# Transformer block: adaLN modulation, differential and latent attention, routed experts

A Trainium2 kernel in Tile, and a series of changes to it. Each change is traced through the code, then its result is given.

The kernel normalises and modulates the input, projects it with weights split into high and low parts, and writes most of the q, k and v heads to DRAM tensors such as `qk_d` and `vd_d`. While it projects, `ada_pieces` computes modulation columns in pieces of 256 and `ada_close` stores them in `ada_d`. An attention loop reloads these heads through `load_head`, then the output projection, second norm, routing and expert stages follow, with `row` reading the modulation back from `ada_d`. TensorE accumulates in PSUM, ScalarE and VectorE evacuate and split, GpSimd gathers and scatters expert rows, and the Sync queue carries most loads and stores. Tile derives every semaphore from the tile accesses, and each tag's buffer count decides when a new tile may take an earlier tile's slot.

## The inputs

The reference program's inputs, by name, type and shape:

~~~text
x: float32 [1, 1024, 1024]
c: float32 [1, 1024]
w_ada: float32 [1, 1024, 6144]
b_ada: float32 [1, 6144]
norm1_g: float32 [1, 1024]
w_in: float32 [1, 1024, 2112]
q_a_norm_g: float32 [1, 256]
w_q_up: float32 [1, 256, 768]
kv_a_norm_g: float32 [1, 256]
w_kv_up: float32 [1, 256, 1024]
lambda_q1: float32 [1, 64]
lambda_k1: float32 [1, 64]
lambda_q2: float32 [1, 64]
lambda_k2: float32 [1, 64]
subln_g: float32 [1, 128]
w_out: float32 [1, 1024, 1024]
norm2_g: float32 [1, 1024]
w_router_group: float32 [1, 1024, 4]
b_router_group: float32 [1, 4]
w_router_expert: float32 [1, 1024, 32]
b_router_expert: float32 [1, 32]
w_expert_gate: float32 [1, 32, 1024, 512]
w_expert_up: float32 [1, 32, 1024, 512]
w_expert_down: float32 [1, 32, 512, 1024]
final_norm_g: float32 [1024]
~~~

## The kernel

This version passes the check below. Parts that the changes do not touch are left out, as marked.

~~~python
import math
from contextlib import ExitStack
import concourse.bass as bass
import concourse.tile as tile
from concourse import mybir
from concourse.masks import make_identity
from concourse._compat import with_exitstack
F32 = mybir.dt.float32
F32R = mybir.dt.float32r
BF16 = mybir.dt.bfloat16
I32 = mybir.dt.int32
AF = mybir.ActivationFunctionType
ALU = mybir.AluOpType
AX = mybir.AxisListType
PSUM = bass.MemoryType.PSUM
DRAM = bass.MemoryType.DRAM
EPS = 1e-6
D = 1024
S = 1024
NT = 8
NE = 32
DE = 512
C = 96
MSC = 192 ** -0.5
DSC = 64 ** -0.5
P1 = 1
PF = 6
ON_POOL = (0, 3)
LAG = 2
T0, T1, T2, T3, TN = 0, 0, 1, 2, 3
SP0, SP1, GU0, NW, NX0 = 2, 3, 13, 14, 4
NX = 2
# ... lines 33 to 40 left out
):
    nc = tc.nc
    V, A, G, T, Y = nc.vector, nc.scalar, nc.gpsimd, nc.tensor, nc.sync
    dbg = dbg or {}
    def f32(ap):
        return ap.bitcast(F32)
    def bcast_rows(src, n, cols):
        return bass.AP(tensor=src.tensor, offset=src.offset, ap=[[0, n], [1, cols]])
    def mm3(ps, ahi, alo, bhi, blo, first, last):
        T.matmul(ps, ahi, bhi, start=first, stop=False)
        T.matmul(ps, ahi, blo, start=False, stop=False)
        T.matmul(ps, alo, bhi, start=False, stop=last)
    consts = ctx.enter_context(tc.tile_pool(name="consts", bufs=1, side="right"))
    dram = ctx.enter_context(tc.tile_pool(name="dram", bufs=1, space=DRAM))
    ident = consts.tile([128, 128], F32, name="ident")
    make_identity(nc, ident)
    ones = consts.tile([128, 128], F32, name="ones")
    V.memset(ones, 1.0)
    epsc = consts.tile([128, 1], F32, name="epsc")
    V.memset(epsc, EPS)
    colsb = consts.tile([128, 72], F32, name="colsb")
    a1 = consts.tile([128, 8], F32, name="a1")
    b1 = consts.tile([128, 8], F32, name="b1")
    nlam = consts.tile([128, 1], F32, name="nlam")
    kpes = ExitStack()
    kpep = kpes.enter_context(tc.tile_pool(name="kpe", bufs=1, side="right"))
    K1pe = kpep.tile([128, S], F32R, name="K1pe")
    KLpe = kpep.tile([64, S], F32R, name="KLpe")
    ada_d = dram.tile([1, 6 * D], F32, name="ada_d")
    qk_d = dram.tile([4, 5, 128, S], F32R, name="qk_d")
    vd_d = dram.tile([4, 128, NT, 2, 128], F32R, name="vd_d")
    mq_d = dram.tile([4, 5, 128, S], F32R, name="mq_d")
    vm_d = dram.tile([4, 128, NT, 2, 128], F32R, name="vm_d")
    mix_d = dram.tile([NT, 128, 8, 2, 128], F32R, name="mix_d")
    h2_d = dram.tile([S, D], F32, name="h2_d")
    x2_d = dram.tile([S, D], F32, name="x2_d")
    NR = -(-S // C)
    wts = consts.tile([128, NT, 2], F32, name="wts")
    pos = consts.tile([128, NT, 2], F32, name="pos")
    cnt = consts.tile([128, NE], F32, name="cnt")
    BIG = 4096
    xr = x[0].rearrange("(t p) d -> p t d", p=128)
    wi = w_in[0].rearrange("(k p) n -> p k n", p=128)
    RT = dict(reuse_waits="tile")
    cTs, hTs, s1 = ExitStack(), ExitStack(), ExitStack()
    ps1 = s1.enter_context(tc.tile_pool(name="s1ps", bufs=1, space=PSUM, **RT))
    sx = s1.enter_context(tc.tile_pool(name="s1x", bufs=1, side="right"))
    hTp = hTs.enter_context(tc.tile_pool(name="hT", bufs=1))
    wps = ExitStack()
    wp = wps.enter_context(tc.tile_pool(name="w1", bufs=3, side="right", **RT))
    cosb = sx.tile([128, NT, 32], F32, name="cosb")
    sinb = sx.tile([128, NT, 2, 32], F32, name="sinb")
    hThi = hTp.tile([128, 8, S], F32R, name="hThi")
    hTlo = hTp.tile([128, 8, S], F32R, name="hTlo")
    def store(dst, src):
        Y.dma_start(f32(dst), f32(src))
    def w_tiles():
        return (wp.tile([128, 4, 512], F32, name="wraw", tag="wraw", bufs=2),
                wp.tile([128, 4, 512], F32R, name="whi", tag="whi"),
                wp.tile([128, 4, 512], F32R, name="wlo", tag="wlo"))
    def split_w(tiles, src, ks, width):
        raw, hi, lo = (w[:, ks, :width] for w in tiles)
        Y.dma_start(raw, src)
        A.copy(hi, raw)
        V.tensor_sub(lo, raw, f32(hi))
    wa = w_ada[0].rearrange("(p k) n -> p k n", k=8)
    def ada_load(pool, n, bufs):
        w = pool.tile([128, 8, 256], F32, name="adaw", tag="adaw", bufs=bufs)
        Y.dma_start(w, wa[:, :, n * 256:(n + 1) * 256])
        return w
    def ada_sum(pool, w, eng, bufs=4):
        acc = pool.tile([128, 256], F32, name="adaacc", tag="adaacc", bufs=bufs)
        if eng is V:
            V.tensor_scalar(acc, w[:, 0], sc[:, 0:1], None, op0=ALU.mult)
            for k in range(1, 8):
                V.scalar_tensor_tensor(acc, w[:, k], sc[:, k:k + 1], acc, op0=ALU.mult, op1=ALU.add)
        else:
            for k in range(8):
                A.activation(w[:, k], w[:, k], AF.Copy, scale=sc[:, k:k + 1])
# ... lines 120 to 122 left out
        return acc
    def in_proj(t, width, w, ps, ds=range(8)):
        for d in ds:
            hi, lo = w[d // 4][1:]
            mm3(ps, hThi[:, d, t * 128:(t + 1) * 128], hTlo[:, d, t * 128:(t + 1) * 128],
                hi[:, d % 4, :width], lo[:, d % 4, :width], d == 0, d == 7)
    w_ahead = {}
    def in_w(col, width):
        if col in w_ahead:
            return w_ahead[col]
        w = [w_tiles() for _ in range(2)]
        for j in range(2):
            split_w(w[j], wi[:, 4 * j:4 * j + 4, col:col + width], slice(0, 4), width)
        w_ahead[col] = w
        return w
    def rope(pool, ps, m, t, o):
        t1 = pool.tile([128, m, 2, 32], F32, name="rt1", tag="rt1")
        t2 = pool.tile([128, m, 2, 32], F32, name="rt2", tag="rt2")
        cb = cosb[:, t][:, None, None, :].to_broadcast([128, m, 2, 32])
        V.tensor_mul(t1, ps, cb)
        for h in range(2):
            V.tensor_mul(t2[:, :, h], ps[:, :, 1 - h],
                         sinb[:, t, h][:, None, :].to_broadcast([128, m, 32]))
        ov = o.rearrange("p m c (h d) -> p m c h d", h=2)
        V.tensor_add(ov[:, :, 0], t1, t2)
        A.copy(ov[:, :, 1], ov[:, :, 0])
    def flip(tiles):
        ptr = ps1.tile([128, 512], F32, name="ptr", tag="tr", bufs=2)
        for i, tl in enumerate(tiles):
            T.transpose(ptr[:, i * 128:(i + 1) * 128], tl, ident)
        return ptr
    def split_q(hi, lo, src, src_lo, hi_lo, scale):
        A.activation(hi, src, AF.Copy, scale=scale)
        V.scalar_tensor_tensor(lo, src_lo, scale, f32(hi_lo), op0=ALU.mult, op1=ALU.subtract)
    def split_v(pool, pz, dst, t):
        vs = pool.tile([128, 2, 512], F32R, name="vs", tag="vs", bufs=2)
        A.copy(vs[:, 0], pz)
        V.tensor_sub(vs[:, 1], pz, f32(vs[:, 0]))
        for l in range(2):
            Y.dma_start(f32(dst[:, :, t, l].rearrange("h p d -> p h d")),
                        f32(vs[:, l].rearrange("p (h d) -> p h d", h=4)))
    def zps():
        return ps1.tile([128, 512], F32, name="pz", tag="z", bufs=4)
    def mps():
        return ps1.tile([128, 512], F32, name="pmi", tag="mi", bufs=2)
    sc = consts.tile([128, 8], F32, name="sc")
    with tc.tile_pool(name="s1a", bufs=2, **RT) as sa, tc.tile_pool(name="s1r", bufs=1, **RT) as sr:
        cc = sr.tile([128, 8], F32, name="cc")
        Y.dma_start(cc, c[0].rearrange("(p k) -> p k", k=8))
        A.activation(sc, cc, AF.Silu)
        rows = sr.tile([72, 128], F32, name="rows")
# ... lines 174 to 182 left out
        def load_x(t):
            xt = sa.tile([128, D], F32, name="xt", tag="xt", bufs=8)
            Y.dma_start(xt, xr[:, t])
            return xt
        def norm_x(xt, on_act):
            st = sa.tile([128, 4], F32, name="st", tag="st", bufs=4)
            A.activation(hThi[:, 6:8, 512:], xt.rearrange("p (a b) -> p a b", a=2), AF.Square, accum_out=st[:, 0:1])
            A.activation(st[:, 1:2], st[:, 0:1], AF.Sqrt, bias=epsc, scale=1.0 / D)
            V.reciprocal(st[:, 2:3], st[:, 1:2])
            if on_act:
                A.activation(xt, xt, AF.Copy, scale=st[:, 2:3])
            else:
                V.tensor_scalar(xt, xt, st[:, 2:3], None, op0=ALU.mult)
        def flip_x(xs, j, half):
            hs = slice(half * 512, half * 512 + 512)
            ptr = flip([xt[:, j * 128:(j + 1) * 128] for xt in xs])
            hf = sa.tile([128, 512], F32, name="hf", tag="hf", bufs=2)
            A.activation(hThi[:, j, hs], ptr, AF.Identity, bias=b1[:, j:j + 1], scale=a1[:, j:j + 1])
            V.tensor_scalar(hf, ptr, a1[:, j:j + 1], b1[:, j:j + 1], op0=ALU.mult, op1=ALU.add)
            V.tensor_sub(hTlo[:, j, hs], hf, f32(hThi[:, j, hs]))
        wq0 = [w_tiles() for _ in range(2)]
        zs = [zps() for t in range(4)]
        adas = [ada_load(sa, 0, 3), ada_load(sa, 4, 3)]
        xs = [load_x(t) for t in range(4)]
        for xt in xs:
            norm_x(xt, False)
        xs2 = []
        t8 = sr.tile([128, 8], F32, name="t8")
        for i in range(4):
            qs = slice(2 * i, 2 * i + 2)
            if i:
                adas = [ada_load(sa, i, 3), ada_load(sa, 4 + i, 3)]
            split_w(wq0[i // 2], wi[:, 2 * i:2 * i + 2, 576:1088], slice(2 * (i % 2), 2 * (i % 2) + 2), 512)
            pab = mps()
            for s, w in enumerate(adas):
                if i == 0 and s == 0:
# ... lines 219 to 222 left out
                    continue
                acc = ada_sum(sa, w, V if s else G, 2)
                for j in range(2):
                    T.matmul(pab[:, 2 * s + j:2 * s + j + 1], acc[:, j * 128:(j + 1) * 128], ones[:, 0:1],
# ... lines 227 to 229 left out
            V.scalar_tensor_tensor(a1[:, qs], t8[:, qs], 1.0, colsb[:, 48 + 2 * i:50 + 2 * i],
                                   op0=ALU.add, op1=ALU.mult)
            for j in range(2 * i, 2 * i + 2):
                flip_x(xs, j, 0)
            for t in range(4):
                in_proj(t, 512, wq0, zs[t], range(2 * i, 2 * i + 2))
            xs2.append(load_x(4 + i))
            norm_x(xs2[i], True)
        Y.dma_start(cosb, cos_t.rearrange("(t p) d -> p t d", p=128))
        Y.dma_start(sinb[:, :, 1], sin_t.rearrange("(t p) d -> p t d", p=128))
        V.tensor_scalar(sinb[:, :, 0], sinb[:, :, 1], -1.0, None, op0=ALU.mult)
        for j in range(8):
            flip_x(xs2, j, 1)
        lr = sr.tile([1, 4, 64], F32, name="lr")
        for i, l in enumerate((lambda_q1, lambda_k1, lambda_q2, lambda_k2)):
            Y.dma_start(lr[:, i], l)
        lw = sr.tile([1, 2, 64], F32, name="lw")
        ls = sr.tile([1, 4], F32, name="ls")
        V.tensor_mul(lw, lr[:, 0::2], lr[:, 1::2])
        V.reduce_sum(ls[:, 0:2], lw, axis=AX.X)
        A.activation(ls[:, 2:4], ls[:, 0:2], AF.Exp)
        V.tensor_scalar(ls[:, 0:1], ls[:, 2:3], -1.0, -LAM0, op0=ALU.mult, op1=ALU.add)
        V.tensor_add(ls[:, 1:2], ls[:, 0:1], ls[:, 3:4])
        plam = mps()
# ... lines 254 to 256 left out
    ap = aps.enter_context(tc.tile_pool(name="s1m", bufs=2, side="right", **RT))
    ada_next, ada_open = [8], []
    def ada_piece(eng):
        n = ada_next[0]
        ada_next[0] += 1
        ada_open.append((n, ada_sum(ap, ada_load(ap, n, 2), eng)))
        ada_close(2)
    ADA = ("", "G", "GVV", "GVV", "VG", "VG", "VG", "VG", "V", "", "", "")
    def ada_pieces(place):
        for e in ADA[place]:
            ada_piece(V if e == "V" else G)
    def ada_close(left):
        while len(ada_open) > left:
            n, acc = ada_open.pop(0)
            pr = mps()
            T.matmul(pr[0:1, :256], ones[:, 0:1], acc, start=True, stop=True)
            br = ap.tile([1, 256], F32, name="br", tag="br")
            cs = slice(n * 256, n * 256 + 256)
            Y.dma_start(br, b_ada[:, cs])
            V.tensor_add(br, pr[0:1, :256], br)
            Y.dma_start(ada_d[:, cs], br)
    with tc.tile_pool(name="s1b", bufs=2, **RT) as sb:
        for which in range(2):
            w = in_w(1088, 512) if which else wq0
            for half in range(2):
                if half:
                    in_w(1600 if which else 1088, 512)
                rps = []
                hs = slice(half * 512, half * 512 + 512)
                for t in range(4 * half, 4 * half + 4):
                    if which == half == 0:
                        pz = zs[t]
                    else:
                        pz = zps()
                        in_proj(t, 512, w, pz)
                    rp = sb.tile([128, 8, 2, 64], F32, name="rp", tag="rp", bufs=5)
                    rope(sb, pz.rearrange("p (m h d) -> p m h d", m=8, h=2), 8, t, rp)
                    rps.append(rp)
                for h in range(4):
                    if which:
                        kl = sb.tile([128, 512], F32R, name="kl", tag="stg", bufs=6)
                    for i in range(2):
                        ptr = flip([rp[:, 2 * h + i].rearrange("p c d -> p (c d)") for rp in rps])
                        st = sb.tile([128, 512], F32R, name="stg", tag="stg", bufs=6)
                        if which:
                            A.copy(st, ptr)
                            r = slice(64 * i, 64 * i + 64)
                            V.tensor_sub(kl[r], ptr[r], f32(st[r]))
                            store(qk_d[h, 2 + i, :, hs], st)
                        else:
                            r = slice(64, 128) if i == 0 else slice(0, 64)
                            split_q(st, st[r], ptr, ptr[r], st[r], DSC)
                            store(qk_d[h, i, :, hs], st)
                    if which:
                        store(qk_d[h, 4, :, hs], kl)
                ada_pieces(2 * which + half)
    wr = consts.tile([128, 8, 36], F32, name="wr")
    brt = consts.tile([128, 36], F32, name="brt")
# ... lines 315 to 318 left out
    iot = consts.tile([128, 48], F32, name="iot")
# ... lines 320 to 323 left out
    lowt = consts.tile([128, 128], BF16, name="lowt")
    onesb = consts.tile([128, 128], BF16, name="onesb")
# ... lines 326 to 328 left out
    with tc.tile_pool(name="s1c", bufs=2, **RT) as sb:
        w = in_w(1600, 512)
        for t in range(NT):
            if t == 4:
                in_w(0, 256)
            pz = zps()
            in_proj(t, 512, w, pz)
            split_v(sb, pz, vd_d, t)
            ada_pieces(4 + t)
        ada_close(0)
    aps.close()
    cTp = cTs.enter_context(tc.tile_pool(name="cT", bufs=1, side="right", **RT))
    cThi = cTp.tile([128, 4, S], F32R, name="cThi")
    cTlo = cTp.tile([128, 4, S], F32R, name="cTlo")
    def load_up(wt, n):
        raw, hi, lo = (w.rearrange("p k n -> p (k n)")[:, :2 * n].rearrange("p (k n) -> p k n", k=2) for w in w_tiles())
        Y.dma_start(raw, wt[0].rearrange("(k p) n -> p k n", p=128))
        A.copy(hi, raw)
        V.tensor_sub(lo, raw, f32(hi))
        return hi, lo
    with tc.tile_pool(name="s1d", bufs=2, **RT) as sb:
        for g in range(2):
            width = 320 if g else 256
            w = in_w(256 * g, width)
            for half in range(2):
                if half:
                    if g:
                        up_w = [load_up(w_q_up, 768), load_up(w_kv_up, 1024)]
                    else:
                        in_w(256, 320)
                cns, rps = [], []
                hs = slice(half * 512, half * 512 + 512)
                for t in range(4 * half, 4 * half + 4):
                    pz = zps()
                    in_proj(t, width, w, pz[:, :width])
                    cn = sb.tile([128, 256], F32, name="cn", tag="cn", bufs=6)
                    junk = sb.tile([128, 256], F32, name="junk2", tag="junk2", bufs=1)
                    st = sb.tile([128, 4], F32, name="st2", tag="st2", bufs=4)
                    A.activation(junk, pz[:, :256], AF.Square, accum_out=st[:, 0:1])
                    A.activation(st[:, 1:2], st[:, 0:1], AF.Sqrt, bias=epsc, scale=1.0 / 256)
                    V.reciprocal(st[:, 2:3], st[:, 1:2])
                    V.tensor_scalar(cn, pz[:, :256], st[:, 2:3], None, op0=ALU.mult)
                    cns.append(cn)
                    if g:
                        rp = sb.tile([128, 1, 2, 64], F32, name="rpk", tag="rpk", bufs=5)
                        rope(sb, pz[:, 256:320].rearrange("p (m h d) -> p m h d", m=1, h=2), 1, t, rp)
                        rps.append(rp)
                for j in range(2):
                    jj = 2 * g + j
                    ptr = flip([cn[:, j * 128:j * 128 + 128] for cn in cns])
                    gcol = colsb[:, 56 + jj:57 + jj]
                    A.activation(cThi[:, jj, hs], ptr, AF.Copy, scale=gcol)
                    V.scalar_tensor_tensor(cTlo[:, jj, hs], ptr, gcol, f32(cThi[:, jj, hs]),
                                           op0=ALU.mult, op1=ALU.subtract)
                if g:
                    ptr = flip([rp[:, 0].rearrange("p c d -> p (c d)") for rp in rps])
                    A.copy(K1pe[:, hs], ptr)
                    V.tensor_sub(KLpe[:, hs], ptr[0:64], f32(K1pe[0:64, hs]))
    qw, kw = up_w
    hTs.close()
    NA, NB = 13, 10
    ring_a = ctx.enter_context(tc.tile_pool(name="ring_a", bufs=NA, **RT))
    def tile_a(dtype=F32R, n=1024):
        return ring_a.tile([128, n], dtype, name="ra", tag="ra")
    heads = {}
    def load_head(kind, h, part):
        if h >= 4:
            return
        src, v = (mq_d, vm_d) if kind == "m" else (qk_d, vd_d)
        order = (0, 2, 3, 1, 4) if kind == "m" else (0, 2, 4, 1, 3)
        if part == 0:
            heads[kind, h] = [[None] * 5, None]
        tl = heads[kind, h][0]
        if part == 2:
            vt = vp.tile([128, NT, 2, 128], F32R, name="vt", tag="vt")
            heads[kind, h][1] = vt
            Y.dma_start(f32(vt), f32(v[h]))
            return
        for i in order[:NA - 10] if part == 0 else order[NA - 10:]:
            q = tile_a()
            Y.dma_start(f32(q), f32(src[h, i]))
            tl[i] = q
    with tc.tile_pool(name="s1e", bufs=2, **RT) as sb:
# ... lines 412 to 414 left out
        def to_m(h, i, hs):
            if h == 0:
                return heads["m", 0][0][i][:, hs], lambda: None
            st = sb.tile([128, 512], F32R, name="stg", tag="stg", bufs=6)
            return st, lambda: store(mq_d[h, i, :, hs], st)
# ... lines 420 to 437 left out
        for half in range(2):
            hs = slice(half * 512, half * 512 + 512)
            rps = []
            for t in range(4 * half, 4 * half + 4):
# ... lines 442 to 445 left out
                rp = sb.tile([128, 4, 2, 64], F32, name="rpq", tag="rpq", bufs=6)
# ... lines 447 to 472 left out
    ps2 = s2.enter_context(tc.tile_pool(name="s2ps", bufs=2, space=PSUM, **RT))
    ring_b = ctx.enter_context(tc.tile_pool(name="ring_b", bufs=NB, **RT))
    def tile_b(dtype, *shape):
        return ring_b.tile([128, *shape], dtype, name="rb", tag="rb")
    vps = ExitStack()
    vp = vps.enter_context(tc.tile_pool(name="vp", bufs=2, **RT))
    ep = s2.enter_context(tc.tile_pool(name="ep", bufs=5, **RT))
    sm = s2.enter_context(tc.tile_pool(name="sm", bufs=2, **RT))
    def scores(ps, parts, n):
        ns = slice(512 * n, 512 * n + 512)
        for i, (l, r) in enumerate(parts):
            T.matmul(ps[:, ns], l, r[:, ns], start=i == 0, stop=i == len(parts) - 1)
    s2s = ExitStack()
    pss2 = s2s.enter_context(tc.tile_pool(name="s2s", bufs=2, space=PSUM, side="right", **RT))
    def s_tile():
        return pss2.tile([128, S], F32, name="s", tag="s")
    DOWN = 2.0 ** -40
    subg = consts.tile([128, 1], F32, name="subg")
    V.tensor_scalar(subg, colsb[:, 60:61], (1.0 - LAM0) * DOWN, None, op0=ALU.mult)
    mhalf = consts.tile([128, 4], F32, name="mhalf")
    V.memset(mhalf, -0.5)
    def neg_max(ps):
        mx = sm.tile([128, 1], F32, name="mx", tag="mx", bufs=6)
        V.reduce_max(mx, ps, axis=AX.X, negate=True)
        return mx
    def expo(ps, nb, z):
        e = ep.tile([128, S], F32, name="e", tag="e")
        A.activation(e, ps, AF.Exp, bias=nb, scale=1.0, accum_out=z)
        return e
    def flip_pt(e, pt, qi, b):
        ptr = ps2.tile([128, 512], F32, name="ptr2", tag="tr")
        for i in range(4):
            T.transpose(ptr[:, i * 128:(i + 1) * 128], e[:, (4 * b + i) * 128:(4 * b + i + 1) * 128], ident)
        q = slice(qi * 128, qi * 128 + 128)
        src = ptr.rearrange("p (k q) -> p k q", k=4)
        hi, lo = pt[b]
        A.copy(hi[:, :, q], src)
        return lambda: V.tensor_sub(lo[:, :, q], src, f32(hi[:, :, q]))
    work, outs = [], []
    def pv(n):
        for _ in range(min(n, len(work))):
            f, k = work.pop(0)
            f(k)
    def queue_pv(vt, pt, done):
        box = []
        def step(k):
            if k == 0:
                box.append(ps2.tile([128, 512], F32, name="po", tag="pv"))
            po = box[0]
            hi, lo = pt[k // 4]
            mm3(po, vt[:, k, 0], vt[:, k, 1], hi[:, k % 4], lo[:, k % 4], k == 0, k == 7)
            if k == 7:
                outs.append(done(po))
        work.extend((step, k) for k in range(8))
    def put_mix(po, h, cch):
        kept = h == KEPT and cch == 0
        o = (vp if kept else sm).tile([128, 2, 512], F32R, name="om", tag="om", bufs=2 - kept)
        if kept:
            own.append(o)
        A.copy(o[:, 0], po)
        V.tensor_sub(o[:, 1], po, f32(o[:, 0]))
        for l in range(0 if kept else 2):
            Y.dma_start(f32(mix_d[4 * cch:4 * cch + 4, :, h, l].rearrange("t p q -> p t q")),
                        f32(o[:, l].rearrange("p (t q) -> p t q", t=4)))
    KEPT, own = 3, []
    def mla_out(po, h, cch):
        yield 0
        put_mix(po, h, cch)
    def diff_out(po, h, cch):
        yield 0
        ysb = sm.tile([128, 512], F32, name="ysb", tag="ysb", bufs=1)
        A.copy(ysb, po)
        sq = sm.tile([128, 512], F32, name="sq", tag="sq", bufs=1)
# ... lines 546 to 548 left out
        pss = ps2.tile([128, 512], F32, name="pss", tag="tr")
        for i in range(4):
            T.matmul(pss[:, i:i + 1], sq[:, i * 128:(i + 1) * 128], ones[:, 0:1], start=True, stop=True)
        r = sm.tile([128, 5, 4], F32, name="r", tag="r")
# ... lines 553 to 563 left out
        prb = ps2.tile([128, 512], F32, name="prb", tag="tr")
# ... lines 565 to 571 left out
    def hook(place):
        if place == 0:
            active.extend([g, next(g)] for g in outs)
            outs.clear()
        for a in list(active):
            if a[1] == place:
                a[1] = next(a[0], None)
                if a[1] is None:
                    active.remove(a)
    pts = {}
    def pt_of(kind, u):
        if u % 4 == 0:
            pts[kind] = [[tile_b(F32R, 4, 512) for _ in range(2)] for _ in range(2)]
        return pts[kind]
    def chunk_done(kind, u):
        if u % 4 == 3:
            h, cch = u // 8, u // 4 % 2
            queue_pv(heads[kind, h][1], pts[kind],
                     lambda po: (mla_out if kind == "m" else diff_out)(po, h, cch))
    OFF = 2
# ... lines 592 to 598 left out
    def load_wo(n):
        for k in range(len(wo_raw), len(wo_raw) + n):
            wo_raw.append(tile_a(F32))
            Y.dma_start(wo_raw[k], wo[:, k])
    def split_wo():
        hi, lo = (tile_b(F32R, 2, 1024) for _ in range(2))
        for i in range(2):
            raw = wo_raw[2 * len(WO) + i]
            A.copy(hi[:, i], raw)
            V.tensor_sub(lo[:, i], raw, f32(hi[:, i]))
        WO.append((hi, lo))
    em = ed = half_d = None
    for n in range(32 + OFF + 1):
        u, n = n, n - OFF
        is_m, is_d = 0 <= n < 32, u < 32
        if is_m:
# ... lines 615 to 617 left out
            zm = sm.tile([128, 2], F32, name="z", tag="z", bufs=6)
# ... lines 619 to 649 left out
        if is_d:
# ... lines 651 to 653 left out
            zd = sm.tile([128, 4], F32, name="zd", tag="zd", bufs=6)
# ... lines 655 to 704 left out
    pmp = s3.enter_context(tc.tile_pool(name="s3pm", bufs=4, space=PSUM, side="right", **RT))
    mixt, pms, xt3, x2s, sts, h2s, hTs3 = ({} for _ in range(7))
    def load_x(t):
        xt3[t] = tile_a(F32)
        Y.dma_start(xt3[t], xr[:, t])
    def load_mix(t):
        mixt[t] = vp.tile([128, NT, 2, 128], F32R, name="vt", tag="vt")
        if t < 4:
            for ks in (slice(0, KEPT), slice(KEPT + 1, 8)):
                Y.dma_start(f32(mixt[t][:, ks]), f32(mix_d[t, :, ks]))
        else:
            Y.dma_start(f32(mixt[t]), f32(mix_d[t]))
    def out_proj(t, ks, n):
        if (t, n) not in pms:
            pms[t, n] = pmp.tile([128, 512], F32, name="pm", tag="pm")
# ... lines 720 to 756 left out
    rx = ctx.enter_context(tc.tile_pool(name="rx", bufs=NX0, side="right", **RT))
    xbp = ctx.enter_context(tc.tile_pool(name="xbp", bufs=1, side="right"))
    tg = xbp.tile([C, NE], I32, name="tg")
    wt = xbp.tile([C, NE], F32, name="wt")
    tok = xbp.tile([128, NT], F32, name="tok")
    G.iota(tok, pattern=[[128, NT]], base=-BIG, channel_multiplier=1, allow_small_or_imprecise_dtypes=True)
    halves = xbp.tile([128, 2 * NT, 2], F32, name="halves")
# ... lines 764 to 766 left out
    iot_s = xbp.tile([128, C], F32, name="iot_s")
    G.iota(iot_s, pattern=[[1, C]], base=0, channel_multiplier=0, allow_small_or_imprecise_dtypes=True)
    xbufs = []
    def x_buf(pool):
        xbufs.append(pool.tile([C, D], F32, name="xb%d" % len(xbufs)))
        G.memset(xbufs[-1], 0.0)
    def gather(xb, gi):
        G.indirect_dma_start(out=xb, out_offset=None, in_=h2_d,
                             in_offset=bass.IndirectOffsetOnAxis(ap=gi, axis=0),
                             bounds_check=S - 1, oob_is_err=False)
    ps3 = s3.enter_context(tc.tile_pool(name="s3ps", bufs=2, space=PSUM, **RT))
    rc = s3.enter_context(tc.tile_pool(name="rc", bufs=1, **RT))
    sp = s3.enter_context(tc.tile_pool(name="sp", bufs=1, **RT))
    def row(off, r):
        Y.dma_start(r, ada_d[:, off:off + D].to_broadcast(list(r.shape)))
        return r
    def residual(t, n):
        if n == 0:
            x2s[t] = tile_a(F32)
            sts[t] = sp.tile([128, 8], F32, name="st3", tag="st3", bufs=3)
# ... lines 787 to 807 left out
    def flip_h2(t):
        hTs3[t] = tile_a(F32).rearrange("p (k q) -> p k q", k=8)
        for b in range(2):
            ptr = ps3.tile([128, 512], F32, name="ptr3", tag="tr")
            for i in range(4):
                j = 4 * b + i
                T.transpose(ptr[:, i * 128:(i + 1) * 128], h2s[t][:, j * 128:(j + 1) * 128], ident)
            A.copy(hTs3[t][:, 4 * b:4 * b + 4], ptr.rearrange("p (k q) -> p k q", k=4))
    def logits(t):
        pl = ps3.tile([128, 512], F32, name="pl", tag="rt")
        for j in range(8):
            T.matmul(pl[:, 0:36], hTs3[t][:, j], wr[:, j], start=j == 0, stop=j == 7)
        V.tensor_add(LG[:, t], pl[:, 0:36], brt)
    def small(shape, name):
        return sp.tile([128] + shape, F32, name=name, tag=name)
    def top_hot(o, m, v, d):
        n, w = v.shape[1:]
        V.reduce_max(m, v, axis=AX.X)
        k = small([NA, 8], "fk")[:, :n, :w]
        kk = small([NA], "fm")[:, :n]
        V.tensor_tensor(k, v, m[:, :, None].to_broadcast([128, n, w]), op=ALU.is_equal)
        V.tensor_mul(k, k, d[:, None, :].to_broadcast([128, n, w]))
        V.reduce_max(kk, k, axis=AX.X)
        V.tensor_tensor(o, k, kk[:, :, None].to_broadcast([128, n, w]), op=ALU.is_equal)
    def choose(ts):
# ... lines 833 to 840 left out
        for k in range(2):
            o = small([NA, 8], "o%d" % k)[:, :n]
            top_hot(o, M2[:, k, ts], es, d8)
            if k == 0:
                V.scalar_tensor_tensor(es, o, -3.0e38, es, op0=ALU.mult, op1=ALU.add)
            V.tensor_mul(OH[:, ts, k].rearrange("p t (g e) -> p t g e", g=4), ogb,
                         o[:, :, None, :].to_broadcast([128, n, 4, 8]))
        V.tensor_add(OB[:, ts], OH[:, ts, 0], OH[:, ts, 1])
    def rank(ts):
        pc = ps3.tile([128, 512], F32, name="pc", tag="rt")
        for i, t in enumerate(range(ts.start, ts.stop)):
            before = [OB[:, u] for u in range(ts.start, t)] + ([obs] if ts.start else [])
            o = pc[:, i * NE:(i + 1) * NE]
            T.matmul(o, lowt, OB[:, t], start=True, stop=not before)
            for j, b in enumerate(before):
                T.matmul(o, onesb, b, start=False, stop=j == len(before) - 1)
        if ts.start:
            for j, b in enumerate([obs] + [OB[:, u] for u in range(ts.start, ts.stop)]):
                T.matmul(pc[:, (NT - NA) * NE:(NT - NA + 1) * NE], onesb, b, start=j == 0, stop=j == NT - NA)
        return pc
    def spread(o, vals, ts, eng):
        m, n = 2 * (ts.stop - ts.start), vals.shape[2]
        oh = OH[:, ts].rearrange("p t k e -> p (t k) e")
        eng.tensor_mul(o.rearrange("p a (b c) -> p a b c", c=NE), oh[:, :, None, :].to_broadcast([128, m, n, NE]),
                       vals[:, :, :, None].to_broadcast([128, m, n, NE]))
    def place(ts, pc):
        n = ts.stop - ts.start
        oc = small([NA, 2, NE], "oc")[:, :n]
        V.tensor_mul(oc, OH[:, ts], pc[:, 0:n * NE].rearrange("p (t e) -> p t e", e=NE)[:, :, None, :]
                     .to_broadcast([128, n, 2, NE]))
        V.reduce_sum(RK[:, ts], oc, axis=AX.X)
        m = 2 * n
        V.tensor_tensor(AT[ts.start], iot_s[:, None, :].to_broadcast([128, m, C]),
                        RK[:, ts].rearrange("p t k -> p (t k)")[:, :, None].to_broadcast([128, m, C]), op=ALU.is_equal)
    def table(ps, vals, ts):
        at, v, t0 = AT[ts.start], vals[ts.start], ts.start
        n = v.shape[2]
        for i in range(2 * (ts.stop - t0)):
            T.matmul(ps[:C, 0:n], at[:, i], v[:, i],
                     start=t0 + i == 0, stop=2 * t0 + i == 2 * NT - 1)
    def soften(ts):
        n = ts.stop - ts.start
        V.tensor_sub(GE[:, ts], LG[:, ts, 0:4], GM[:, ts, None].to_broadcast([128, n, 4]))
        V.tensor_sub(EM[:, ts], M2[:, 1, ts], M2[:, 0, ts])
        A.activation(GE[:, ts], GE[:, ts], AF.Exp)
        A.activation(EM[:, ts], EM[:, ts], AF.Exp)
    def weigh(ts, eng):
        n = ts.stop - ts.start
        ge, em, gs = GE[:, ts], EM[:, ts], small([NA], "gs")[:, :n]
        V.reduce_sum(gs, ge, axis=AX.X)
        V.scalar_tensor_tensor(gs, em, 1.0, gs, op0=ALU.add, op1=ALU.mult)
        V.reciprocal(wts[:, ts, 0], gs)
        V.tensor_mul(wts[:, ts, 1], wts[:, ts, 0], em)
        w3 = sp.tile([128, 2 * NA, 3], BF16, name="w3", tag="w3", bufs=2)[:, :2 * n]
# ... lines 895 to 902 left out
    def keep_pos(ts):
        n = ts.stop - ts.start
        oc = small([NA, 2, NE], "oc")[:, :n]
        V.tensor_mul(oc, OH[:, ts], i32[:, None, None, :].to_broadcast([128, n, 2, NE]))
        V.reduce_sum(pos[:, ts], oc, axis=AX.X)
        V.scalar_tensor_tensor(pos[:, ts], RK[:, ts], float(NE), pos[:, ts], op0=ALU.mult, op1=ALU.add)
    NA = 5
    LG = rc.tile([128, NT, 36], F32, name="LG")
    GM = rc.tile([128, NT], F32, name="GM")
    M2 = rc.tile([128, 2, NT], F32, name="M2")
    GE = rc.tile([128, NT, 4], F32, name="GE")
    EM = rc.tile([128, NT], F32, name="EM")
    OH = rc.tile([128, NT, 2, NE], F32, name="OH")
    OB = rc.tile([128, NT, NE], BF16, name="OB")
    obs = rc.tile([128, NE], BF16, name="obs")
    RK = rc.tile([128, NT, 2], F32, name="RK")
    def pair_tile(w):
        r = tile_a(BF16, 2048)[:, 0:2 * NT * w].rearrange("p (a b) -> p a b", b=w)
        return {0: r[:, 0:2 * NA], NA: r[:, 2 * NA:]}
    gate1 = row(2 * D, rc.tile([128, D], F32, name="gate1"))
    B2 = row(3 * D, rc.tile([128, D], F32, name="B2"))
    G2 = row(4 * D, rc.tile([128, D], F32, name="G2"))
    n2 = tile_a(F32)
    Y.dma_start(n2, norm2_g.to_broadcast([128, D]))
    load_x(1)
    order, raws, used = [], {}, set()
# ... lines 929 to 933 left out
    def load_w(n, eng=Y):
        while len(raws) < min(n, 6 * NE):
            k = len(raws)
            kind, e, i = order[k]
            r = tile_b(F32, 4, 512) if k % NW >= NX0 else rx.tile([128, 4, 512], F32, name="rx", tag="rx")
            raws[kind, e, i] = r
            eng.dma_start(r, (wg, wu)[i // 2][e, :, 4 * (i % 2):4 * (i % 2) + 4] if kind == "g" else
                          wd[e, :, :, 512 * i:512 * i + 512])
    def load_free(key):
        used.add(key)
        while NW <= len(raws) < 6 * NE:
            k = len(raws)
            ahead = min(NW, max(WL, NW - (k - K0) // KS))
            if order[k - ahead] not in used:
                break
            load_w(k + 1, A if ahead < NW else Y)
    def split_e(raw, half):
        hi, lo = (tile_a().rearrange("p (k f) -> p k f", k=2) for _ in range(2))
        A.copy(hi, raw[:, 2 * half:2 * half + 2])
        V.tensor_sub(lo, raw[:, 2 * half:2 * half + 2], f32(hi))
        return hi, lo
    LEAD, LEAD1, ES = 5, 3, 28
    splits = []
    def split_to(n):
        while len(splits) < min(n, 8 * NE):
            e, ch = divmod(len(splits), 8)
            key = "g", e, ch // 2
            if key not in raws:
                break
            splits.append(split_e(raws[key], ch % 2))
            if ch % 2:
                load_free(key)
    tA, tB = slice(0, NA), slice(NA, NT)
    for t in range(NT + 1):
        if t == 0:
# ... lines 969 to 977 left out
        if t == NT:
            load_w(GU0)
            split_to(SP0)
            weigh(tA, G)
        flips = [0, 1] if t == 2 else [t - 1] if t > 2 else []
        for u in flips:
            flip_h2(u)
# ... lines 985 to 987 left out
        if t == 0:
            residual(t, 0)
            V.scalar_tensor_tensor(G2, G2, 1.0, n2, op0=ALU.add, op1=ALU.mult)
        if t == NA + 1:
            choose(tA)
            EI, EW, AT = (pair_tile(w) for w in (2 * NE, 3 * NE, C))
# ... lines 994 to 1000 left out
        if t + 2 < NT:
            load_mix(t + 2)
            load_x(t + 2)
        if t < 5:
            load_w((1, 2, 3, 5, 6)[t])
# ... lines 1006 to 1013 left out
    pid, pwt = (pmp.tile([128, 512], F32, name="pt3", tag="pm") for _ in range(2))
# ... lines 1015 to 1022 left out
    tgf = sp.tile([C, NE], F32, name="tgf", tag="tgf")
# ... lines 1024 to 1047 left out
    ps4 = s4.enter_context(tc.tile_pool(name="s4ps", bufs=2, space=PSUM, **RT))
    xp = s4.enter_context(tc.tile_pool(name="xp", bufs=1, **RT))
    mp = s4.enter_context(tc.tile_pool(name="mp", bufs=2, **RT))
    for i in range(NX):
        x_buf(xp)
    gate2 = row(5 * D, xp.tile([C, D], F32, name="gate2"))
    NBM = 24
    thr = xp.tile([128, NR - 1], F32, name="thr")
    io = xp.tile([128, NBM], F32, name="io")
    inc2 = xp.tile([128, 2, NE], F32, name="inc")
    ei = xp.tile([128, 3, NBM], F32, name="ei")
    eii = xp.tile([128, 2, NBM], I32, name="eii")
    blk = xp.tile([128, 1], F32, name="blk")
    st = xp.tile([128, NT, 4], F32, name="st5")
    tlast = xp.tile([C, 1], F32, name="tlast")
# ... lines 1063 to 1087 left out
    def raw_w(src):
        r = tile_b(F32, 4, 512)
        Y.dma_start(r, src)
        return r
    def scatter(y, si):
        G.indirect_dma_start(out=x2_d, out_offset=bass.IndirectOffsetOnAxis(ap=si, axis=0),
                             in_=y, in_offset=None, bounds_check=S - 1, oob_is_err=False, compute_op=ALU.add)
    def flip4(src, b):
        ptr = ps4.tile([128, 512], F32, name="ptr4", tag="tr")[:, 0:4 * C]
        for i in range(4):
            j = 4 * b + i
            T.transpose(ptr[:, i * C:(i + 1) * C], src[:, j * 128:(j + 1) * 128], ident[:C, :C])
        return ptr
    def glu_gate(pg):
        sg = mp.tile([C, DE], F32, name="sg", tag="sg", bufs=1)
        A.activation(sg, pg, AF.Silu)
        return sg
    def glu_up(sg, pu):
        V.tensor_mul(sg, sg, pu)
        return sg
    def hidden_T(hm):
        ptr = flip4(hm, 0)
        hT = mp.tile([128, 4, C], F32, name="hmT", tag="hmT")
        V.tensor_copy(hT.rearrange("p a b -> p (a b)"), ptr)
        return hT
    def down(hT, w, y, n, wcol):
        e, w = (w, raws["d", w, n]) if isinstance(w, int) else (None, w)
        pd = ps4.tile([128, 512], F32, name="pd", tag="pd")[:C]
        for k in range(4):
            T.matmul(pd, hT[:, k], w[:, k], start=k == 0, stop=k == 3)
        ns = slice(n * 512, n * 512 + 512)
        V.scalar_tensor_tensor(y[:, ns], pd, wcol, gate2[:, ns], op0=ALU.mult, op1=ALU.mult)
        load_free(("d", e, n))
    def y_tile():
        return mp.tile([C, D], F32, name="y4", tag="y4")
    def half_ps(name, rows=C):
        return ps4.tile([128, DE], F32, name=name, tag=name)[:rows]
    def x_in(e):
        if e < NE:
            gather(xbufs[e % NX], tg[:, e:e + 1])
    def x_T(xb):
        xT = mp.tile([128, 2, 8, C], F32R, name="xT", tag="xT")
        for b in range(2):
            ptr = flip4(xb, b)
            o = [xT[:, l, 4 * b:4 * b + 4].rearrange("p a b -> p (a b)") for l in range(2)]
            A.copy(o[0], ptr)
            V.tensor_sub(o[1], ptr, f32(o[0]))
        return xT
    def chunk(ps, xT, e, ch):
        split_to(8 * e + ch + 1 + (LEAD if e < ES else LEAD1))
        hi, lo = splits[8 * e + ch]
        for k2 in range(2):
            k = 2 * (ch % 4) + k2
            mm3(ps, xT[:, 0, k], xT[:, 1, k], hi[:, k2], lo[:, k2], k == 0, k == 7)
# ... lines 1142 to 1188 left out
    yl = [mp.tile([C, D], F32R, name="yl", tag="xT") for _ in range(2)]
# ... lines 1190 to 1194 left out
    def add_last(t):
        for n in range(2):
            ps = half_ps(("pg", "pu")[n], 128)
            ns = slice(n * 512, n * 512 + 512)
            for i in range(2):
                T.matmul(ps, lastp[:, t * 128:(t + 1) * 128], yl[i][:, ns], start=i == 0, stop=i == 1)
            V.tensor_add(xs[t][:, ns], xs[t][:, ns], ps)
    def square(t):
        mos[t] = tile_b(F32, 2, D)[:, 0]
        A.activation(mos[t], xs[t], AF.Square, accum_out=st[:, t, 0:1])
        A.activation(st[:, t, 2:3], st[:, t, 0:1], AF.Sqrt, bias=epsc, scale=1.0 / D)
    def final(t):
        V.reciprocal(st[:, t, 3:4], st[:, t, 2:3])
        mo = mos[t]
        if t in ON_POOL:
            A.activation(mo, xs[t], AF.Copy, scale=st[:, t, 3:4])
            G.tensor_mul(mo, mo, fg)
        else:
            V.scalar_tensor_tensor(mo, xs[t], st[:, t, 3:4], fg, op0=ALU.mult, op1=ALU.mult)
        Y.dma_start(ov[:, t], mo)
# ... lines 1215 to 1225 left out
    with tc.For_i(0, nb, 1) as i:
        er = Y.value_load(eii[0:1, 0, bass.ds(i, 1)], min_val=0, max_val=NE - 1)
        cr = mp.tile([128, NBM + 2], F32, name="cr", tag="cr")
# ... lines 1229 to 1232 left out
        ptw = ps4.tile([128, 512], F32, name="ptw", tag="tr")[:C]
        V.tensor_scalar(ats, iot_s, float(NE), cr[:, NBM:NBM + 1], op0=ALU.mult, op1=ALU.add)
        for j in range(2 * NT):
            t, k = divmod(j, 2)
            oa, tw = (mp.tile([128, w], F32, name=n, tag=n) for w, n in ((C, "oa"), (2, "tw")))
# ... lines 1238 to 1241 left out
        iv = mp.tile([C, 1], I32, name="iv", tag="iv")
# ... lines 1243 to 1272 left out
_INS = ['x', 'c', 'w_ada', 'b_ada', 'norm1_g', 'w_in', 'q_a_norm_g', 'w_q_up', 'kv_a_norm_g', 'w_kv_up',
# ... lines 1274 to 1276 left out
def _rope_tables():
    import numpy as np
    inv = (10000.0 ** (-np.arange(0, 64, 2, dtype=np.float32) / np.float32(64))).astype(np.float32)
    ang = (np.arange(S, dtype=np.float32)[:, None] * inv[None, :]).astype(np.float32)
    return {"cos_t": np.cos(ang).astype(np.float32), "sin_t": np.sin(ang).astype(np.float32)}
def kernel(**inputs):
# ... lines 1283 to 1290 left out
    for name, a in named:
        arrays[f"in_{name}_dram"] = a
        args[name] = nc.dram_tensor(f"in_{name}_dram", a.shape, _mybir.dt.from_np(a.dtype), kind="ExternalInput").ap()
    args["out"] = nc.dram_tensor("out_0_dram", (1, S, D), F32, kind="ExternalOutput").ap()
# ... lines 1295 to 1299 left out
~~~

## The check

Each version is built for the chip and then run in the instruction-level simulator with its race detector on. The run must end, and the outputs must be finite and agree with the reference within bounds. A version can fail by a data race (a PSUM bank conflict among them), a semaphore race, a deadlock, NaN or inf, wrong values, a read of memory that it has not written, or a refusal by the build. The simulator fills memory that was never written with NaN and refuses most reads of bytes that still belong to an earlier tile. Tile gives a tile its slot at its first write; tiles of one tag take their slots in the order in which the code first writes them, while other ready work may be reordered; a deadlock over slots is found when the kernel is built.

## Change 1, to the kernel above

~~~diff
--- before.py
+++ after.py
@@ -127,17 +127,14 @@
             mm3(ps, hThi[:, d, t * 128:(t + 1) * 128], hTlo[:, d, t * 128:(t + 1) * 128],
                 hi[:, d % 4, :width], lo[:, d % 4, :width], d == 0, d == 7)
     w_ahead = {}
-    def in_w(col, width):
-        if col in w_ahead:
-            return w_ahead[col]
-        w = [w_tiles() for _ in range(2)]
-        for j in range(2):
+    def in_w(col, width, parts=2):
+        w = w_ahead.setdefault(col, [])
+        for j in range(len(w), parts):
+            w.append(w_tiles())
             split_w(w[j], wi[:, 4 * j:4 * j + 4, col:col + width], slice(0, 4), width)
-        w_ahead[col] = w
         return w
-    def rope(pool, ps, m, t, o):
-        t1 = pool.tile([128, m, 2, 32], F32, name="rt1", tag="rt1")
-        t2 = pool.tile([128, m, 2, 32], F32, name="rt2", tag="rt2")
+    def rope(pool, ps, m, t, o, tmp=None):
+        t1, t2 = tmp or [pool.tile([128, m, 2, 32], F32, name=n, tag=n) for n in ("rt1", "rt2")]
         cb = cosb[:, t][:, None, None, :].to_broadcast([128, m, 2, 32])
         V.tensor_mul(t1, ps, cb)
         for h in range(2):
~~~

The change lets `in_w` build a column's weight tiles in parts and resume from `w_ahead`, and lets `rope` take its two temporaries from the caller. Two things are to be checked: whether every `in_w` call returns two filled parts in a slot order that the `wraw`, `whi` and `wlo` buffers can serve, and whether `t1` and `t2` remain distinct tiles of the shapes `rope` writes.

Every printed `in_w` call passes two arguments, so `parts` is 2. A column's first call finds an empty list and runs j = 0 and 1. A later call finds length 2, loops over nothing and returns the same list. First writes come in the order raw, hi, lo of part 0, then of part 1, which is the kernel's order too, so no column waits for other tiles than it did there. `whi` and `wlo` have three buffers each. With both parts of `wq0` held, part 0 of column 1088 takes the third, and part 1 waits for `wq0[0]`, last read by `in_proj` for tokens 4 to 7. Those matmuls need no weight of column 1088, so the wait ends. `wraw` has two buffers, each freed by its part's `A.copy` and `V.tensor_sub`.

The printed `rope` calls pass five arguments, so `tmp` is `None` and the list is built. It makes two tiles of shape `[128, m, 2, 32]` under the tags `rt1` and `rt2`, which share no slot. `t1` is filled by one multiply and `t2` by the two over `h`, before `V.tensor_add` reads both.

Verdict: it passes the check.

Result: the version passed the check.

## Change 2, on top of change 1

~~~diff
--- before.py
+++ after.py
@@ -24,6 +24,7 @@
 MSC = 192 ** -0.5
 DSC = 64 ** -0.5
 P1 = 1
+W1, W2, TQ = 2, 7, 0
 PF = 6
 ON_POOL = (0, 3)
 LAG = 2
@@ -162,6 +163,11 @@
         return ps1.tile([128, 512], F32, name="pz", tag="z", bufs=4)
     def mps():
         return ps1.tile([128, 512], F32, name="pmi", tag="mi", bufs=2)
+    def turn_q(rps, h, i, st, hs):
+        ptr = flip([rp[:, 2 * h + i].rearrange("p c d -> p (c d)") for rp in rps])
+        r = slice(64, 128) if i == 0 else slice(0, 64)
+        split_q(st, st[r], ptr, ptr[r], st[r], DSC)
+        store(qk_d[h, i, :, hs], st)
     sc = consts.tile([128, 8], F32, name="sc")
     with tc.tile_pool(name="s1a", bufs=2, **RT) as sa, tc.tile_pool(name="s1r", bufs=1, **RT) as sr:
         cc = sr.tile([128, 8], F32, name="cc")
@@ -179,7 +185,8 @@
         V.tensor_copy(colsb, pcol[:, 0:72])
         def load_x(t):
             xt = sa.tile([128, D], F32, name="xt", tag="xt", bufs=8)
-            Y.dma_start(xt, xr[:, t])
+            if t is not None:
+                Y.dma_start(xt, xr[:, t])
             return xt
         def norm_x(xt, on_act):
             st = sa.tile([128, 4], F32, name="st", tag="st", bufs=4)
@@ -235,8 +242,41 @@
         Y.dma_start(cosb, cos_t.rearrange("(t p) d -> p t d", p=128))
         Y.dma_start(sinb[:, :, 1], sin_t.rearrange("(t p) d -> p t d", p=128))
         V.tensor_scalar(sinb[:, :, 0], sinb[:, :, 1], -1.0, None, op0=ALU.mult)
-        for j in range(8):
-            flip_x(xs2, j, 1)
+        def adaw():
+            return sa.tile([128, 8, 256], F32, name="adaw", tag="adaw", bufs=3)
+        def rope_q(pz, t, rp):
+            tmp = adaw()
+            rope(None, pz.rearrange("p (m h d) -> p m h d", m=8, h=2), 8, t, rp,
+                 [tmp[:, 2 * k:2 * k + 2].rearrange("p a (b c d) -> p (a b) c d", c=2, d=32) for k in range(2)])
+        def turn_half(rps, h, hs):
+            stg = sa.tile([128, 2, 512], F32R, name="xt", tag="xt", bufs=8)
+            for c in range(2):
+                turn_q(rps, h, c, stg[:, c], hs)
+        rps, at, zs2 = [], [0] * 4, []
+        for i in range(4):
+            rps.append(load_x(None).rearrange("p (m c d) -> p m c d", m=8, c=2))
+            rope_q(zs[i], i, rps[i])
+            zs[i] = None
+            for j in range(2 * i, 2 * i + 2):
+                flip_x(xs2, j, 1)
+            if i == 2:
+                in_w(1088, 512, 1)
+            zs2.append(zps())
+            if i == 3:
+                in_proj(7, 512, wq0, zs2[3], range(4))
+                at[3] = 4
+                in_w(1088, 512)
+            for k in range(i + 1):
+                in_proj(4 + k, 512, wq0, zs2[k], range(at[k], 2 * i + 2))
+                at[k] = 2 * i + 2
+                if i == 3:
+                    if k % 2 == 0:
+                        pair = adaw().rearrange("p (n a) (b c d) -> p n (a b) c d", n=2, c=2, d=64)
+                    rps.append(pair[:, k % 2])
+                    rope_q(zs2[k], 4 + k, rps[4 + k])
+                    turn_half(rps[0:4], k, slice(0, 512))
+        for h in range(4):
+            turn_half(rps[4:8], h, slice(512, 1024))
         lr = sr.tile([1, 4, 64], F32, name="lr")
         for i, l in enumerate((lambda_q1, lambda_k1, lambda_q2, lambda_k2)):
             Y.dma_start(lr[:, i], l)
@@ -273,40 +313,29 @@
             V.tensor_add(br, pr[0:1, :256], br)
             Y.dma_start(ada_d[:, cs], br)
     with tc.tile_pool(name="s1b", bufs=2, **RT) as sb:
-        for which in range(2):
-            w = in_w(1088, 512) if which else wq0
-            for half in range(2):
-                if half:
-                    in_w(1600 if which else 1088, 512)
-                rps = []
-                hs = slice(half * 512, half * 512 + 512)
-                for t in range(4 * half, 4 * half + 4):
-                    if which == half == 0:
-                        pz = zs[t]
-                    else:
-                        pz = zps()
-                        in_proj(t, 512, w, pz)
-                    rp = sb.tile([128, 8, 2, 64], F32, name="rp", tag="rp", bufs=5)
-                    rope(sb, pz.rearrange("p (m h d) -> p m h d", m=8, h=2), 8, t, rp)
-                    rps.append(rp)
-                for h in range(4):
-                    if which:
-                        kl = sb.tile([128, 512], F32R, name="kl", tag="stg", bufs=6)
-                    for i in range(2):
-                        ptr = flip([rp[:, 2 * h + i].rearrange("p c d -> p (c d)") for rp in rps])
-                        st = sb.tile([128, 512], F32R, name="stg", tag="stg", bufs=6)
-                        if which:
-                            A.copy(st, ptr)
-                            r = slice(64 * i, 64 * i + 64)
-                            V.tensor_sub(kl[r], ptr[r], f32(st[r]))
-                            store(qk_d[h, 2 + i, :, hs], st)
-                        else:
-                            r = slice(64, 128) if i == 0 else slice(0, 64)
-                            split_q(st, st[r], ptr, ptr[r], st[r], DSC)
-                            store(qk_d[h, i, :, hs], st)
-                    if which:
-                        store(qk_d[h, 4, :, hs], kl)
-                ada_pieces(2 * which + half)
+        w = in_w(1088, 512)
+        for half in range(2):
+            if half:
+                in_w(1600, 512)
+            rps = []
+            hs = slice(half * 512, half * 512 + 512)
+            for t in range(4 * half, 4 * half + 4):
+                pz = zps()
+                in_proj(t, 512, w, pz)
+                rp = sb.tile([128, 8, 2, 64], F32, name="rp", tag="rp", bufs=5)
+                rope(sb, pz.rearrange("p (m h d) -> p m h d", m=8, h=2), 8, t, rp)
+                rps.append(rp)
+            for h in range(4):
+                kl = sb.tile([128, 512], F32R, name="kl", tag="stg", bufs=6)
+                for i in range(2):
+                    st = sb.tile([128, 512], F32R, name="stg", tag="stg", bufs=6)
+                    ptr = flip([rp[:, 2 * h + i].rearrange("p c d -> p (c d)") for rp in rps])
+                    A.copy(st, ptr)
+                    r = slice(64 * i, 64 * i + 64)
+                    V.tensor_sub(kl[r], ptr[r], f32(st[r]))
+                    store(qk_d[h, 2 + i, :, hs], st)
+                store(qk_d[h, 4, :, hs], kl)
+            ada_pieces(2 + half)
     wr = consts.tile([128, 8, 36], F32, name="wr")
     brt = consts.tile([128, 36], F32, name="brt")
     Y.dma_start(wr[:, :, 0:4], w_router_group[0].rearrange("(k p) n -> p k n", p=128))
~~~

The change moves the q projection, `rope` and stores for all tokens into the first stage, reusing `xt` and `adaw` slots, and leaves the k pass with `ada_pieces(2 + half)`. Two things are to be checked: whether `wq0[0]` has had its last read in program order when `in_w(1088, 512)` needs its slots, and whether the remaining `ada_pieces` calls write every column of `ada_d` that is read.

`in_proj` picks its part by `d // 4`, so d = 0 to 3 reads `wq0[0]`. Tokens 0 to 3 finished all eight d in the earlier loop. At i == 2 tokens 4, 5 and 6 reach `at[k]` = 6. At i == 3 the line `in_proj(7, 512, wq0, zs2[3], range(4))` gives token 7 its first four. Only then does `in_w(1088, 512)` build its second part, the fourth `whi` tile on three buffers. The later calls start at d = 6 or 4 and read `wq0[1]` alone, so the slot can be released.

`ADA` holds 0, 1, 3, 3, 2, 2, 2, 2, 1, 0, 0, 0 letters, 16 in all. With `ada_next` starting at 8 they are pieces 8 to 23, which end at column 6143. The k pass calls places 2 and 3, and `ada_pieces(4 + t)` calls places 4 to 11, so place 1 is never called. That is 6 + 9 = 15 pieces, the last numbered 22.

Columns 5888 to 6143 of `ada_d` are never written. `gate2 = row(5 * D, xp.tile([C, D], F32, name="gate2"))` reads columns 5120 to 6143 into 96 partitions, so a quarter of that read is unwritten memory.

Verdict: it produces NaN or inf.

Result: the version produced NaN or inf.

~~~text
NonfiniteError: ada_d_78 has 24576 nan elements, 25%
~~~

## Change 3, on top of change 1

~~~diff
--- before.py
+++ after.py
@@ -24,6 +24,7 @@
 MSC = 192 ** -0.5
 DSC = 64 ** -0.5
 P1 = 1
+W1, W2, TQ = 2, 7, 0
 PF = 6
 ON_POOL = (0, 3)
 LAG = 2
@@ -162,6 +163,11 @@
         return ps1.tile([128, 512], F32, name="pz", tag="z", bufs=4)
     def mps():
         return ps1.tile([128, 512], F32, name="pmi", tag="mi", bufs=2)
+    def turn_q(rps, h, i, st, hs):
+        ptr = flip([rp[:, 2 * h + i].rearrange("p c d -> p (c d)") for rp in rps])
+        r = slice(64, 128) if i == 0 else slice(0, 64)
+        split_q(st, st[r], ptr, ptr[r], st[r], DSC)
+        store(qk_d[h, i, :, hs], st)
     sc = consts.tile([128, 8], F32, name="sc")
     with tc.tile_pool(name="s1a", bufs=2, **RT) as sa, tc.tile_pool(name="s1r", bufs=1, **RT) as sr:
         cc = sr.tile([128, 8], F32, name="cc")
@@ -179,7 +185,8 @@
         V.tensor_copy(colsb, pcol[:, 0:72])
         def load_x(t):
             xt = sa.tile([128, D], F32, name="xt", tag="xt", bufs=8)
-            Y.dma_start(xt, xr[:, t])
+            if t is not None:
+                Y.dma_start(xt, xr[:, t])
             return xt
         def norm_x(xt, on_act):
             st = sa.tile([128, 4], F32, name="st", tag="st", bufs=4)
@@ -235,8 +242,41 @@
         Y.dma_start(cosb, cos_t.rearrange("(t p) d -> p t d", p=128))
         Y.dma_start(sinb[:, :, 1], sin_t.rearrange("(t p) d -> p t d", p=128))
         V.tensor_scalar(sinb[:, :, 0], sinb[:, :, 1], -1.0, None, op0=ALU.mult)
-        for j in range(8):
-            flip_x(xs2, j, 1)
+        def adaw():
+            return sa.tile([128, 8, 256], F32, name="adaw", tag="adaw", bufs=3)
+        def rope_q(pz, t, rp):
+            tmp = adaw()
+            rope(None, pz.rearrange("p (m h d) -> p m h d", m=8, h=2), 8, t, rp,
+                 [tmp[:, 2 * k:2 * k + 2].rearrange("p a (b c d) -> p (a b) c d", c=2, d=32) for k in range(2)])
+        def turn_half(rps, h, hs):
+            stg = sa.tile([128, 2, 512], F32R, name="xt", tag="xt", bufs=8)
+            for c in range(2):
+                turn_q(rps, h, c, stg[:, c], hs)
+        rps, at, zs2 = [], [0] * 4, []
+        for i in range(4):
+            rps.append(load_x(None).rearrange("p (m c d) -> p m c d", m=8, c=2))
+            rope_q(zs[i], i, rps[i])
+            zs[i] = None
+            for j in range(2 * i, 2 * i + 2):
+                flip_x(xs2, j, 1)
+            if i == 2:
+                in_w(1088, 512, 1)
+            zs2.append(zps())
+            if i == 3:
+                in_proj(7, 512, wq0, zs2[3], range(4))
+                at[3] = 4
+                in_w(1088, 512)
+            for k in range(i + 1):
+                in_proj(4 + k, 512, wq0, zs2[k], range(at[k], 2 * i + 2))
+                at[k] = 2 * i + 2
+                if i == 3:
+                    if k % 2 == 0:
+                        pair = adaw().rearrange("p (n a) (b c d) -> p n (a b) c d", n=2, c=2, d=64)
+                    rps.append(pair[:, k % 2])
+                    rope_q(zs2[k], 4 + k, rps[4 + k])
+                    turn_half(rps[0:4], k, slice(0, 512))
+        for h in range(4):
+            turn_half(rps[4:8], h, slice(512, 1024))
         lr = sr.tile([1, 4, 64], F32, name="lr")
         for i, l in enumerate((lambda_q1, lambda_k1, lambda_q2, lambda_k2)):
             Y.dma_start(lr[:, i], l)
@@ -273,40 +313,28 @@
             V.tensor_add(br, pr[0:1, :256], br)
             Y.dma_start(ada_d[:, cs], br)
     with tc.tile_pool(name="s1b", bufs=2, **RT) as sb:
-        for which in range(2):
-            w = in_w(1088, 512) if which else wq0
-            for half in range(2):
-                if half:
-                    in_w(1600 if which else 1088, 512)
-                rps = []
-                hs = slice(half * 512, half * 512 + 512)
-                for t in range(4 * half, 4 * half + 4):
-                    if which == half == 0:
-                        pz = zs[t]
-                    else:
-                        pz = zps()
-                        in_proj(t, 512, w, pz)
-                    rp = sb.tile([128, 8, 2, 64], F32, name="rp", tag="rp", bufs=5)
-                    rope(sb, pz.rearrange("p (m h d) -> p m h d", m=8, h=2), 8, t, rp)
-                    rps.append(rp)
-                for h in range(4):
-                    if which:
-                        kl = sb.tile([128, 512], F32R, name="kl", tag="stg", bufs=6)
-                    for i in range(2):
-                        ptr = flip([rp[:, 2 * h + i].rearrange("p c d -> p (c d)") for rp in rps])
-                        st = sb.tile([128, 512], F32R, name="stg", tag="stg", bufs=6)
-                        if which:
-                            A.copy(st, ptr)
-                            r = slice(64 * i, 64 * i + 64)
-                            V.tensor_sub(kl[r], ptr[r], f32(st[r]))
-                            store(qk_d[h, 2 + i, :, hs], st)
-                        else:
-                            r = slice(64, 128) if i == 0 else slice(0, 64)
-                            split_q(st, st[r], ptr, ptr[r], st[r], DSC)
-                            store(qk_d[h, i, :, hs], st)
-                    if which:
-                        store(qk_d[h, 4, :, hs], kl)
-                ada_pieces(2 * which + half)
+        w = in_w(1088, 512)
+        for half in range(2):
+            if half:
+                in_w(1600, 512)
+            rps = []
+            hs = slice(half * 512, half * 512 + 512)
+            for t in range(4 * half, 4 * half + 4):
+                pz = zps()
+                in_proj(t, 512, w, pz)
+                rp = sb.tile([128, 8, 2, 64], F32, name="rp", tag="rp", bufs=5)
+                rope(sb, pz.rearrange("p (m h d) -> p m h d", m=8, h=2), 8, t, rp)
+                rps.append(rp)
+            for h in range(4):
+                kl = sb.tile([128, 512], F32R, name="kl", tag="stg", bufs=6)
+                for i in range(2):
+                    st = sb.tile([128, 512], F32R, name="stg", tag="stg", bufs=6)
+                    ptr = flip([rp[:, 2 * h + i].rearrange("p c d -> p (c d)") for rp in rps])
+                    A.copy(st, ptr)
+                    r = slice(64 * i, 64 * i + 64)
+                    V.tensor_sub(kl[r], ptr[r], f32(st[r]))
+                    store(qk_d[h, 2 + i, :, hs], st)
+                store(qk_d[h, 4, :, hs], kl)
     wr = consts.tile([128, 8, 36], F32, name="wr")
     brt = consts.tile([128, 36], F32, name="brt")
     Y.dma_start(wr[:, :, 0:4], w_router_group[0].rearrange("(k p) n -> p k n", p=128))
~~~

The change moves the q projection into the first stage on `xt` and `adaw` slots, and leaves a k pass without `ada_pieces` calls. Two things are to be checked: whether the pieces still made by `ada_pieces(4 + t)` cover every `ada_d` column that `row` reads, and whether three `adaw` slots suffice for the two `pair` tiles and each `tmp` until `turn_half` has read the pairs.

`ada_next` starts at 8 and each letter of `ADA` makes one piece of 256 columns. The k pass now ends each half without a call, so only `ada_pieces(4 + t)` is left, for places 4 to 11. Their letters number 2, 2, 2, 2, 1, 0, 0 and 0, nine pieces, 8 to 16. `ada_close(0)` stores the last of them, so `ada_d` is filled from column 2048 to 4351.

The row at `2 * D` needs pieces 8 to 11 and the row at `3 * D` pieces 12 to 15, all present. `G2` reads columns 4096 to 5119 into 128 partitions, and only piece 16 lies there. Its other 768 columns are memory never written. `gate2`, at `5 * D`, lacks all its columns too, but its `row` call comes later in the code.

The three `adaw` slots are enough. `rope` writes its temporaries before `rp`, so for tokens 4 to 7 the order is `tmp`, first `pair`, `tmp`, `tmp`, second `pair`, `tmp`. Each `tmp` is free once its `V.tensor_add` has read it, so two pairs and one `tmp` are the most held together. The unwritten part of `G2` is what breaks.

Verdict: it produces NaN or inf.

Result: the version produced NaN or inf.

~~~text
NonfiniteError: ada_d_78 has 98304 nan elements, 75%
~~~

## Change 4, to the kernel above

~~~diff
--- before.py
+++ after.py
@@ -276,40 +276,29 @@
             V.tensor_add(br, pr[0:1, :256], br)
             Y.dma_start(ada_d[:, cs], br)
     with tc.tile_pool(name="s1b", bufs=2, **RT) as sb:
-        for which in range(2):
-            w = in_w(1088, 512) if which else wq0
-            for half in range(2):
-                if half:
-                    in_w(1600 if which else 1088, 512)
-                rps = []
-                hs = slice(half * 512, half * 512 + 512)
-                for t in range(4 * half, 4 * half + 4):
-                    if which == half == 0:
-                        pz = zs[t]
-                    else:
-                        pz = zps()
-                        in_proj(t, 512, w, pz)
-                    rp = sb.tile([128, 8, 2, 64], F32, name="rp", tag="rp", bufs=5)
-                    rope(sb, pz.rearrange("p (m h d) -> p m h d", m=8, h=2), 8, t, rp)
-                    rps.append(rp)
-                for h in range(4):
-                    if which:
-                        kl = sb.tile([128, 512], F32R, name="kl", tag="stg", bufs=6)
-                    for i in range(2):
-                        ptr = flip([rp[:, 2 * h + i].rearrange("p c d -> p (c d)") for rp in rps])
-                        st = sb.tile([128, 512], F32R, name="stg", tag="stg", bufs=6)
-                        if which:
-                            A.copy(st, ptr)
-                            r = slice(64 * i, 64 * i + 64)
-                            V.tensor_sub(kl[r], ptr[r], f32(st[r]))
-                            store(qk_d[h, 2 + i, :, hs], st)
-                        else:
-                            r = slice(64, 128) if i == 0 else slice(0, 64)
-                            split_q(st, st[r], ptr, ptr[r], st[r], DSC)
-                            store(qk_d[h, i, :, hs], st)
-                    if which:
-                        store(qk_d[h, 4, :, hs], kl)
-                ada_pieces(2 * which + half)
+        w = in_w(1088, 512)
+        for half in range(2):
+            if half:
+                in_w(1600, 512)
+            rps = []
+            hs = slice(half * 512, half * 512 + 512)
+            for t in range(4 * half, 4 * half + 4):
+                pz = zps()
+                in_proj(t, 512, w, pz)
+                rp = sb.tile([128, 8, 2, 64], F32, name="rp", tag="rp", bufs=5)
+                rope(sb, pz.rearrange("p (m h d) -> p m h d", m=8, h=2), 8, t, rp)
+                rps.append(rp)
+            for h in range(4):
+                kl = sb.tile([128, 512], F32R, name="kl", tag="stg", bufs=6)
+                for i in range(2):
+                    st = sb.tile([128, 512], F32R, name="stg", tag="stg", bufs=6)
+                    ptr = flip([rp[:, 2 * h + i].rearrange("p c d -> p (c d)") for rp in rps])
+                    A.copy(st, ptr)
+                    r = slice(64 * i, 64 * i + 64)
+                    V.tensor_sub(kl[r], ptr[r], f32(st[r]))
+                    store(qk_d[h, 2 + i, :, hs], st)
+                store(qk_d[h, 4, :, hs], kl)
+            ada_pieces(2 + half)
     wr = consts.tile([128, 8, 36], F32, name="wr")
     brt = consts.tile([128, 36], F32, name="brt")
     Y.dma_start(wr[:, :, 0:4], w_router_group[0].rearrange("(k p) n -> p k n", p=128))
~~~

The change replaces the two-pass loop over `which` in the `s1b` stage with a single k pass that ends each half with `ada_pieces(2 + half)`. Two things are to be checked: whether `qk_d[h, 0]` and `qk_d[h, 1]` are written for both halves before `load_head` reads them, and whether the `ada_pieces` calls that remain write all columns of `ada_d` that `row` reads.

In the kernel the pass with `which` = 0 ropes the q projection and ends in `store(qk_d[h, i, :, hs], st)` for i = 0 and 1. The diff deletes that branch. The pass that stays has two stores, `store(qk_d[h, 2 + i, :, hs], st)` and `store(qk_d[h, 4, :, hs], kl)`, so it writes planes 2, 3 and 4 alone. The q sums in `zs` for tokens 0 to 3 are accumulated and read by nobody, and tokens 4 to 7 get no projection with `wq0`.

`load_head` for the differential heads takes `order` as `(0, 2, 4, 1, 3)`. With `NA` = 13, part 0 loads planes 0, 2 and 4. Its first transfer is the whole `[128, S]` plane `qk_d[h, 0]`, of which no element has been written in either half. Plane 1 is just as empty.

The second place is broken as well. Places 2 to 11 of `ADA` give 3 + 3 + 9 = 15 pieces, 8 to 22, and columns 5888 to 6143 of `ada_d` stay unwritten. Of the printed `row` calls only that of `gate2` reads them, in the expert stage, far behind the attention loop, so the empty q planes are met first.

Verdict: it produces NaN or inf.

Result: the version produced NaN or inf.

~~~text
NonfiniteError: qk_d_79 has 131072 nan elements, 100%
~~~
